# A change to a kernel

A Trainium2 kernel in raw Bass. Each change is traced through the code before it is run; then its result is given, and at the end why.

## The inputs

From the reference program:

~~~python
D_MODEL = 1024
BATCH = 1
SEQ = 1024
DEPTH = 1
N_META = 16
CHUNK = 64
GDN_HEADS = 8
GDN_DK = 128
GDN_DV = 128
GDN_CONV = 4
RET_HEADS = 4
RET_DK = 256
RET_DV = 256
D_FF = 2816
FFN_CONV = 3
ROPE_BASE = 10000.0
EPS = 1e-6
GDN_QK = GDN_HEADS * GDN_DK
GDN_V = GDN_HEADS * GDN_DV
RET_QK = RET_HEADS * RET_DK
RET_V = RET_HEADS * RET_DV
IN_WIDTHS = (GDN_QK, GDN_QK, GDN_V, GDN_V, GDN_HEADS, GDN_HEADS,
             RET_QK, RET_QK, RET_V, RET_V, D_MODEL, D_MODEL)
D_IN = sum(IN_WIDTHS)
SPLIT_IDX = tuple(int(i) for i in np.cumsum(IN_WIDTHS)[:-1])
kernel_name = 'hybrid_gdn_retention_convffn_meta'
_drawn_inputs = setup_inputs
def setup_inputs(seed: int = 0) -> dict:
    key = jax.random.key(seed)
    ks = jax.random.split(key, 16)
    f32 = jnp.float32
    nrm = lambda k, shape, s: jax.random.normal(k, shape, f32) * s
    dt = jnp.exp(jax.random.uniform(ks[6], (DEPTH, GDN_HEADS), f32, math.log(1e-3), math.log(1e-1)))
    return {
        'x': nrm(ks[0], (BATCH, SEQ, D_MODEL), 1.0),
        'meta': nrm(ks[1], (N_META, D_MODEL), 1.0),
        'norm1': 1.0 + nrm(ks[2], (DEPTH, D_MODEL), 0.02),
        'w_in': nrm(ks[3], (DEPTH, D_MODEL, D_IN), D_MODEL ** -0.5),
        'gdn_conv_w': nrm(ks[4], (DEPTH, GDN_CONV, 2 * GDN_QK + GDN_V), GDN_CONV ** -0.5),
        'gdn_a_log': jnp.log(jax.random.uniform(ks[5], (DEPTH, GDN_HEADS), f32, 1.0, 16.0)),
        'gdn_dt_bias': dt + jnp.log(-jnp.expm1(-dt)),
        'gdn_norm': 1.0 + nrm(ks[7], (DEPTH, GDN_DV), 0.02),
        'w_out': nrm(ks[8], (DEPTH, D_MODEL, D_MODEL), D_MODEL ** -0.5),
        'norm2': 1.0 + nrm(ks[9], (DEPTH, D_MODEL), 0.02),
        'w_ffn_up': nrm(ks[10], (DEPTH, D_MODEL, 2 * D_FF), D_MODEL ** -0.5),
        'ffn_conv_w': nrm(ks[11], (DEPTH, FFN_CONV, 2 * D_FF), FFN_CONV ** -0.5),
        'ffn_conv_b': nrm(ks[12], (DEPTH, 2 * D_FF), 0.02),
        'w_ffn_down': nrm(ks[13], (DEPTH, D_FF, D_MODEL), D_FF ** -0.5),
        'norm_f': 1.0 + nrm(ks[14], (D_MODEL,), 0.02),
    }
def setup_inputs(seed=0):
    import zlib
    import numpy as np
    out = dict(_drawn_inputs(seed))
    spreads = {}
    factors = {'norm1': 3.116, 'gdn_norm': 8.0, 'norm2': 10.973, 'ffn_conv_b': 22.117, 'norm_f': 23.601}
    for name, (base, spread) in spreads.items():
        noise = np.random.default_rng([zlib.crc32(name.encode()), seed]).standard_normal(out[name].shape)
        drawn = base * np.exp(spread * noise) if base else spread * noise
        out[name] = __import__('jax').numpy.asarray(drawn.astype(out[name].dtype))
    for name, factor in factors.items():
        out[name] = (out[name] * factor).astype(out[name].dtype)
    return out
~~~

## The kernel

This version passes the check below. Parts that the changes do not touch are left out, as marked.

~~~python
import math
from contextlib import ExitStack
import numpy as np
import concourse.bass as bass
from concourse import mybir
F32 = mybir.dt.float32
F32R = mybir.dt.float32r
ACT = mybir.ActivationFunctionType
ALU = mybir.AluOpType
AX = mybir.AxisListType
SB_BASE, SB_BYTES = 16512, 212832
P = 128
D = 1024
KC = D // P
SEQ = 1024
META = 16
CH = 128
NCH = 9
FRONT = 4
T = FRONT + META + SEQ
TW = NCH * CH
PAD = TW - META - SEQ
# ... lines 23 to 28 left out
FT = D_FF // P
GCONV = 4
FCONV = 3
# ... lines 32 to 35 left out
C_N = C_W // 3
H2 = 516
HP = H2 // 2
XPAD = 2 * H2 - C_W
# ... lines 40 to 49 left out
T_ROT, T_K, T_RV, T_Q, T_V, T_ZB, T_ZA, T_END = 0, 16, 24, 32, 40, 48, 64, 80
# ... lines 51 to 73 left out
C_L5 = C_BELOW + P
C_RDEC = C_L5 + 64
C_RROW = C_RDEC + RH * CH
# ... lines 77 to 86 stand in the diff
NBATCH = 3
B32 = 32
INV_STEPS = 2 + 2 * (B32 - 1)
Q_EPS = EPS * P * P
def shape_constants():
# ... lines 92 to 105 left out
    for h in range(RH):
        dec = np.where(upto, np.exp(np.minimum(i[None, :] - i[:, None], CH) * lg[h]), 0) * scale
        c[:, C_RDEC + CH * h:C_RDEC + CH * h + CH] = dec
        c[:, C_RROW + CH * h:C_RROW + CH * h + CH] = np.exp((i[None, :] + 1) * lg[h])
        c[:, C_RCOL + h] = np.exp((CH - 1 - i) * lg[h]) * scale
# ... lines 111 to 117 left out
def project_block(pe, psum, bank, wh, wl, xh, xl, k, col, n):
    for part, (w, x) in enumerate(((wh, xh), (wh, xl), (wl, xh))):
        for j in range(3):
            mm = pe.matmul(psum[:, bank + j, 0:n], w[:, k, :], x[:, k, col + n * j:col + n * j + n],
                           start=(k == 0 and part == 0), stop=(k == KC - 1 and part == 2))
    return mm
def project(pe, psum, bank, wh, wl, xh, xl, col, n, block_ready=None):
    for k in range(KC):
        if block_ready is not None:
            pe.wait_ge(block_ready, k + 1)
        mm = project_block(pe, psum, bank, wh, wl, xh, xl, k, col, n)
    return mm
def project_two(pe, psum, wh, wl, xh, xl, col, n, block_ready, done, bank=0, by=1):
    for k in range(KC):
        pe.wait_ge(block_ready, k + 1)
        for s in range(SLOTS):
            mm = project_block(pe, psum, bank + 3 * s, wh[s], wl[s], xh, xl, k, col, n)
            if k == KC - 1:
                mm.then_inc(done, by)
def front_plan():
    plan = []
    add = plan.append
    splits_at = {(T_RV - 2, 1): (T_RV,), (T_RV - 2, 2): (T_RV + 1,), (T_RV - 1, 0): (T_RV + 2,), (T_RV - 1, 1): (T_RV + 3,),
                 (T_RV, 0): (T_RV + 4,), (T_RV, 2): (T_RV + 5,), (T_RV + 3, 0): (T_RV + 6,), (T_RV + 3, 2): (T_RV + 7,)}
    loads_at = {(T_RV - 3, 1): (T_RV,), (T_RV - 3, 2): (T_RV + 1,), (T_RV - 2, 1): (T_RV + 2, T_RV + 3),
                (T_RV - 1, 1): (T_RV + 4,), (T_RV, 0): (T_RV + 5,), (T_RV, 2): (T_RV + 6,), (T_RV + 3, 0): (T_RV + 7,),
                (T_RV + 3, 2): (T_Q,)}
    def unit(t, j):
        add(("proj", t, j))
        if j == 0 and not T_RV - 1 <= t < T_Q - 1:
# ... lines 148 to 153 stand in the diff
        for n in loads_at.get((t, j), ()):
            add(("load", n))
    add(("intro",))
# ... lines 157 to 173 left out
    steps = {u: [] for u in range(96)}
    steps[3].append(("abp",))
    for n in range(3):
        steps[4 + 2 * n].append(("ab", n))
    for c in range(NCH):
        at = (28, 29, 31, 32, 34, 37, 40, 43, 46)[c]
        steps[at - 3].append(("m_load", c))
        steps[at].append(("mst", c))
# ... lines 182 to 187 stand in the diff
        steps[u].append(("tin", b))
        if b == 1:
            steps[u + 4].append(("comp", NCH - 1))
        j = 0
        while j < B32 - 1:
            u += 1
            n = min(B32 - 1 - j, 2 if u < 49 or u % 2 else 3)
            steps[u].append(("inv", b, j, j + n))
            j += n
        u += 5 if b == 0 else 1
        steps[u].append(("tout", b))
    steps[51].append(("r_load", 0))
    for c in range(NCH):
        at = 53 + 4 * c
        steps[at].append(("r_sc", c))
        steps[at].append(("r_trk", c))
        steps[at + 1].append(("r_trv", c))
        if c + 1 < NCH:
            steps[at + 1].append(("r_load", c + 1))
        steps[at + 2].append(("r_out", c))
        if c + 1 < NCH:
            steps[at + 2].append(("r_st", c, 0))
            steps[at + 3].append(("r_st", c, 1))
        steps[at + 3].append(("r_ss", c))
    steps[89] += [("dl_a", 0), ("dl_g", 0), ("dl_x", 0)]
# ... lines 213 to 323 left out
    after = 0
# ... lines 325 to 343 left out
def program(nc, io, sc, out):
    with ExitStack() as ctx:
# ... lines 346 to 354 left out
        psum = ctx.enter_context(nc.psum_tensor("a_psum", [P, 8, 512], F32))
        arena = ctx.enter_context(nc.sbuf_tensor("arena", [P, SB_BYTES // 4], F32))
        xh = sb("xh", [P, KC, T], F32R)
        xl = sb("xl", [P, KC, T], F32R)
# ... lines 359 to 368 left out
        fold = sb("fold", [P, B32])
# ... lines 370 to 373 left out
        ext = sb("ext", [P, 10 * 1024 + 512])
# ... lines 375 to 377 left out
        va = [sb(f"v_w4_{n}", [P, KC, 4 * P], F32R, over=place["y"] + 4 * row_bytes * n) for n in range(2)]
        vb1 = [wh2, wl2]
        vb2 = [sb(f"v_w2b_{n}", [P, KC, 2 * P], F32R, over=place["y"] + 2 * row_bytes * n) for n in range(2)]
        diag = sb("diag", [P, GH, P], over=place["o_hi"])
        rv_st = sb("rv_stage", [P, 2, 512], over=place["o_lo"])
# ... lines 383 to 432 left out
        def erow(at, n=1024):
            return tile8(ext[:, at:at + n])
        def brow(n):
            return tile8(post[n][:, 0:1024])
        def wr(t):
            return (erow(4096) if t in (1, T_RV, T_RV + 2) else erow(5120) if t in (2, T_RV + 1) else w_raw[:, :, :])
        def w_seen(t):
            if t in (1, T_RV, T_RV + 2):
                return w_in[1], 16 * (1, T_RV, T_RV + 2).index(t) + 16
            if t in (2, T_RV + 1):
                return w_in[2], 16 * (2, T_RV + 1).index(t) + 16
            return w_in[0], 16 * (1 if t == 0 else t - 1 if t < T_RV else t - 4)
        def w_parts(t):
            n = t - T_RV
            if 0 <= n < 4:
                return [x[:, :, P * n:P * n + P] for x in va]
            if 6 <= n < 8:
                return [x[:, :, P * (n - 6):P * (n - 6) + P] for x in vb2]
            return [wh[t % 2][:, :, :], wl[t % 2][:, :, :]]
        zero, rms = ext[:, 0:1024], ext[:, 6144:6144 + T]
# ... lines 453 to 459 stand in the diff
        r_in = erow(0, 2048)
        rS = ext[:, 3072:5120].rearrange("p (h a e) -> p h a e", h=RH, a=2)
        rsc = erow(5120, 512)
        mg, mk, md = (erow(0), erow(1024)), (erow(2048), erow(3072)), (brow(5), brow(6))
        comp, mb, xb, xc, xt = (ext[:, 5632 + 1024 * n:6656 + 1024 * n] for n in range(5))
# ... lines 465 to 467 left out
        dm5, dm6, dxe, dx, dxt = ext[:, 0:512], ext[64:128, 512:1024], ext[:, 1024:1536], ext[:, 1536:2048], (erow(2048), erow(3072))
# ... lines 469 to 471 left out
        vnew, S = erow(8192), erow(9216)
        dQ = ext[:, 10240:10496].rearrange("p (i c) -> p i c", c=64)
        dxc = [cst[:, C_RDEC + 512 * n:C_RDEC + 512 * n + 512].rearrange("p (a h s) -> p a h s", a=2, h=GH)
               for n in range(2)]
        consts_in, params_in, rope_in, zero_set, zero_done = (sem(n) for n in (
            "consts_in", "params_in", "rope_in", "zero_set", "zero_done"))
        x_in = [sem(f"x_in{n}") for n in range(5)]
        a_xsq, d_xss, pe_xss, rms_ready, normed, x_hi, x_split = (sem(n) for n in (
            "a_xsq", "d_xss", "pe_xss", "rms_ready", "normed", "x_hi", "x_split"))
# ... lines 481 to 485 left out
        rv_stored, rv_ld = ([sem(f"{n}{s}") for s in range(2)] for n in ("rv_stored", "rv_ld"))
        pe_ab, ab_step, rows_out, grow_stored, ab_tile = (sem(n) for n in (
# ... lines 488 to 501 left out
        d_vb, d_kt, kt_st, d_kd, pe_kS, d_R, pe_T, a_v, pe_o, a_os, d_osl, pe_su, d_S, pe_oss = (
            sem(n) for n in ("d_vb", "d_kt", "kt_st", "d_kd", "pe_kS", "d_R", "pe_T", "a_v", "pe_o", "a_os", "d_osl",
# ... lines 504 to 560 left out
        def two_banks(bank):
            return psum[:, bank:bank + 2, :].rearrange("p b c -> p (b c)")
# ... lines 563 to 593 left out
        def quad(mh, nh):
            at0 = XPAD + FCONV - 1 + 512 * nh
            return res[:, 4 * mh:4 * mh + 4, at0:at0 + 512]
        def out_cols(m, n):
            at0 = XPAD + FCONV - 1 + (512, 0, 256)[n]
# ... lines 599 to 610 left out
        def _(sp):
# ... lines 612 to 616 left out
            def store_turned(into, n, big, small, turned, count, done):
                sp.wait_ge(turned, count)
                for g in range(4):
                    at0 = P * n + B32 * g
                    sp.dma_start(into[1:NCH, :, at0:at0 + B32].rearrange("c (b p) s -> p (c b) s", p=B32),
                                 big[B32 * g:B32 * g + B32, :].rearrange("p (b s) -> p b s", s=B32)).then_inc(done, 16)
                    sp.dma_start(into[0, PAD:CH, at0:at0 + B32], small[B32 * g:B32 * g + META, :]).then_inc(done, 16)
            def stored_up_to(t):
                for n in range(2):
                    sp.wait_ge(stored[n], 16 * (8 + sum(1 for m in (*range(T_K, T_RV), *range(T_Q, T_V))
                                                        if m <= t and m % 2 == n)))
            for step in plan:
                kind, a = step[0], step[1:]
                if kind == "intro":
                    sp.dma_start(par[:, :], io["par"][:, 0:PAR_A]).then_inc(params_in, 16)
                    for k in range(KC):
                        if k < 2:
                            sp.dma_start(wr(k), io["w_in"][k]).then_inc(w_in[k], 16)
                        sp.dma_start(y[:, k, :], io["xT"][:, k, :]).then_inc(x_in[(k + 2) // 2 if k > 1 else k], 16)
                    sp.dma_start(cst[:, :], io["cst"]).then_inc(consts_in, 16)
                    sp.dma_start(wr(2), io["w_in"][2]).then_inc(w_in[2], 16)
                    sp.dma_start(ab_w, io["w_ab"]).then_inc(rope_in, 16)
# ... lines 639 to 642 left out
                    sp.dma_start(mix[:, :, 0:LEAD],
                                 row(zero[:, 0:LEAD]).broadcast_to((P, S_N, LEAD))).then_inc(zero_done, 16)
                    sp.dma_start(sc["vt"][0, 0:PAD, :], zero[0:PAD, :]).then_inc(zero_done, 16)
                    sp.dma_start(sc["kt"][0, 0:PAD, :], zero[0:PAD, :]).then_inc(zero_done, 16)
                    for n in ("rvt", "rkt"):
# ... lines 648 to 653 stand in the diff
                elif kind == "rope":
                    i = a[0]
                    store(0, S_RQ + 2 * i, d_rope, 6 * i + 4)
                    store(1, S_RQ + 2 * i + 1, d_rope, 6 * i + 6)
                elif kind == "rturn":
                    for n in range(2 * a[0] - 8, 2 * a[0] - 6):
# ... lines 660 to 674 stand in the diff
                elif kind == "silu":
                    t = a[0]
                    if t < T_V:
                        store(t, S_K + t - T_K if t < T_RV else S_Q + t - T_Q, a_silu, convs_before(t) + 1)
                elif kind == "kturn":
                    n = a[0] - T_K
                    store_turned(sc["kt"], n, kt, kt0, d_kt, 2 * n + 2, kt_st)
                elif kind == "vturn":
                    n = a[0] - T_V
                    store_turned(sc["vt"], n, vt, vt0, d_vt, 2 * n + 2, vt_st)
                elif kind == "r_load":
# ... lines 686 to 692 stand in the diff
                        sp.wait_ge(pe_rsc, c)
                        sp.wait_ge(p_rqd, c)
                    sp.dma_start(r_in, mix[:, S_RQ:S_RQ + 16, c * CH:c * CH + CH]).then_inc(r_ld, 16)
                    if c == 0:
                        for n in range(2):
                            sp.wait_ge(rv_stored[n], 16 * 12)
                        sp.wait_ge(units_done, 3 * T_Q)
# ... lines 700 to 702 left out
                    sp.dma_start(rvs[c % 2].rearrange("p h c -> p (h c)"), sc["rvt"][c]).then_inc(rv_ld[c % 2], 16)
# ... lines 704 to 707 left out
                elif kind == "r_ss":
                    c = a[0]
                    sp.wait_ge(d_ron, c + 1)
                    sp.dma_start(ob[:, :, c * CH:c * CH + CH], r_ost).then_inc(ob_st, 16)
                elif kind == "m_load":
                    c = a[0]
                    if c == 0:
                        stored_up_to(T_RV - 1)
                        sp.wait_ge(zero_done, 80)
# ... lines 717 to 723 left out
                    sp.dma_start(mk[c % 2], mix[:, S_K:S_K + 8, c * CH:c * CH + CH]).then_inc(mk_ld[c % 2], 16)
# ... lines 725 to 742 left out
                elif kind == "dl_a":
# ... lines 744 to 751 left out
                    sp.dma_start(dk[c % 2], mix[:, S_K:S_K + 8, c * CH:c * CH + CH]).then_inc(k_ld[c % 2], 16)
                    sp.dma_start(dq[c % 2], mix[:, S_Q:S_Q + 8, c * CH:c * CH + CH]).then_inc(q_ld[c % 2], 16)
# ... lines 754 to 776 left out
                elif kind == "dl_d":
# ... lines 778 to 782 left out
                    for odd in range(2):
                        for n in range(2):
                            rows_, to = slice(B32 * n, B32 * n + B32), slice(64 * odd + B32 * n, 64 * odd + B32 * n + B32)
                            sp.dma_start(dx[to, :, to], sc["x"][c // BATCH, rows_, 256 * (c % BATCH):256 * (c % BATCH) + 256]
                                         .rearrange("p (i q s) -> p q i s", q=2, s=B32)[:, odd, :, :]).then_inc(db_ld, 16)
                elif kind == "dl_k":
# ... lines 789 to 791 left out
                    elif c == 0:
                        sp.wait_ge(kt_st, 16 * 8 * KC)
# ... lines 794 to 803 left out
                elif kind == "on":
                    c = a[0]
                    sp.wait_ge(d_on, c + 1)
                    sp.dma_start(oa[:, :, c * CH:c * CH + CH], o_ro).then_inc(oa_st, 16)
# ... lines 808 to 923 left out
            for n in range(3):
                at0, w = ((512, 512), (0, 256), (256, 256))[n]
                for m in range(KC):
                    sp.wait_ge(out_d, KC * n + m + 1)
                    sp.dma_start(out[m * P:m * P + P, at0:at0 + w], out_cols(m, n)).then_inc(out_st, 16)
            sp.wait_ge(out_st, 16 * 3 * KC)
        @block.tensor
        def _(pe):
            def turn(src, bank):
                for h in range(8):
                    mm = pe.transpose(psum[:, bank + h // 4, (h % 4) * P:(h % 4) * P + P], src[:, h, :], ident)
                return mm
            for step in plan:
                kind, a = step[0], step[1:]
                if kind == "proj":
                    t, j = a
                    u = 3 * t + j
# ... lines 941 to 956 stand in the diff
                        pe.wait_ge(w_lo, t + 1)
                    if u in (6, 7):
                        pe.wait_ge(rms_ready, 3)
                    else:
                        pe.wait_ge(evac, 3 * T_K - 3 if t == T_K + 1 and j < 2 else u - 1)
                    at0, n = third_columns(t, j)
                    for k in range(KC):
                        for part, (w, x) in enumerate(((wh[t % 2], xh), (wh[t % 2], xl), (wl[t % 2], xh))):
                            mm = pe.matmul(psum[:, u % 2, 0:n], w[:, k, :], x[:, k, at0:at0 + n],
                                           start=(k == 0 and part == 0), stop=(k == KC - 1 and part == 2))
                    mm.then_inc(units_done, 1)
                elif kind == "proj3":
                    t = a[0]
                    pe.wait_ge(w_lo, t + 1)
                    for k in range(KC):
                        if t == T_K:
                            pe.wait_ge(x_split, KC + k + 1)
                        mm = project_block(pe, psum, 2 + 3 * (t - T_K + 1), wh[t % 2], wl[t % 2], xh, xl, k, 0, N3)
# ... lines 975 to 977 left out
                elif kind == "intro":
                    pe.wait_ge(w_lo, 1)
                    def first_two(s, ks):
                        for k in ks:
                            pe.wait_ge(x_split, k + 1)
                            mm = project_block(pe, psum, 2 + 3 * s, wh[s], wl[s], xh, xl, k, 0, N3)
# ... lines 984 to 992 left out
                    pe.wait_ge(d_xss, KC - 1)
                    for bank, at0, c0, c1 in XSS:
# ... lines 995 to 1003 stand in the diff
                        for n in range(2):
                            for g in range(4):
                                mm = pe.matmul(psum[B32 * g:B32 * g + B32, 2 + j, 0:N3], ab_w[:, 2 * g + n, :],
                                               y[:, 2 * g + n, N3 * j:N3 * j + N3], start=(n == 0), stop=(n == 1))
                    mm.then_inc(ab_tile, 1)
# ... lines 1009 to 1015 stand in the diff
                        mm.then_inc(pe_ab, 1)
                    elif a[0] == 1:
# ... lines 1018 to 1024 left out
                elif kind == "r_sc":
# ... lines 1026 to 1028 left out
                    pe.wait_ge(rows_out, 1)
# ... lines 1030 to 1232 left out
            for i in range(NPAIR):
                for n in product_order(i):
# ... lines 1235 to 1247 left out
                    hi, lo = u_high[i % 2][:, n, :, :], quarter_low(i, n)
# ... lines 1249 to 1255 left out
            def down_step(q, m, c0=0, n=512):
                p, k = q // KH, q % KH
                w, x = q % DW, q % DA
                hi, lo = (y[w][:, m * P:m * P + P] for y in (dw_high, dw_low))
# ... lines 1260 to 1305 left out
        def _(act):
# ... lines 1307 to 1312 left out
            def split_high(t):
                act.wait_ge(*w_seen(t))
# ... lines 1315 to 1318 left out
                elif T_RV + 6 <= t < T_Q:
                    act.wait_ge(units_done, RV_B)
                elif t >= 2:
                    act.wait_ge(units_done, 3 * (t - 2) + 3)
                act.activation(w_parts(t)[0], wr(t), ACT.Copy).then_inc(w_hi, 1)
            def y_highs(n):
# ... lines 1325 to 1327 left out
                act.activation(y_hi[:, n - 8, :], acc[:, 0:C_W], ACT.Copy).then_inc(y_high, 1)
            for step in plan:
                kind, a = step[0], step[1:]
                if kind == "intro":
# ... lines 1332 to 1346 left out
                    def first_two(s):
                        act.wait_ge(units_done, 3 * s + 3)
                        act.activation(raw[s][:, :].rearrange("p (b c) -> p b c", b=3),
                                       psum[:, 2 + 3 * s:5 + 3 * s, 0:N3], ACT.Copy).then_inc(evac, 3)
                    act.wait_ge(pe_xss, 1)
                    for bank, at0, c0, c1 in XSS:
                        act.activation(rms[:, c0:c1], psum[:, bank, at0:at0 + c1 - c0], ACT.Ln, bias=eps,
# ... lines 1354 to 1361 left out
                elif kind == "proj":
# ... lines 1363 to 1365 left out
                    at0, n = third_columns(t, j)
                    src = psum[:, u % 2, 0:n]
                    if t < T_K:
                        if j == 0:
                            act.wait_ge(d_rope, 6 * (t // 2) - (3 if t % 2 == 0 else 1))
                        dst = raw[t % 2][:, at0:at0 + n]
# ... lines 1372 to 1381 stand in the diff
                                act.wait_ge(d_rope, 48)
                            else:
                                act.wait_ge(d_conv, 4 * (convs_before(t) - 1))
                        dst = raw[t % 2][:, at0:at0 + n]
                    else:
# ... lines 1387 to 1392 left out
                        dst = raw[t % 2][:, C_N * j:C_N * j + C_N]
                    act.activation(dst, src, ACT.Copy).then_inc(evac, 1)
                elif kind == "proj3":
                    t = a[0]
                    if t < T_K:
                        for k in range(KC):
                            act.wait_ge(normed, k + 1)
# ... lines 1400 to 1403 left out
                            act.activation(xh[:, k, :], y[:, k, :], ACT.Copy).then_inc(x_hi, 1)
                        act.wait_ge(d_rope, 6 * (t // 2) - 1)
                        act.activation(raw[t % 2][:, :].rearrange("p (b c) -> p b c", b=3), psum[:, 2:5, 0:N3],
                                       ACT.Copy).then_inc(evac, 3)
                    else:
                        act.wait_ge(d_rope, 48)
                        act.wait_ge(units_done, 3 * t + 3)
# ... lines 1411 to 1419 stand in the diff
                    if a[0] == 0:
                        act.wait_ge(ab_step, 1)
                        act.activation(gtmp[:, :, GH:2 * GH], turned[:, :, GH:2 * GH], ACT.Exp,
# ... lines 1423 to 1436 left out
                    else:
                        act.wait_ge(pe_ab, 3)
                        act.activation(grows[:, :], psum[0:NCH * GH, 7, 288:416], ACT.Copy).then_inc(rows_out, 1)
                elif kind == "silu":
# ... lines 1441 to 1452 left out
                    act.activation(st[t % 2][:, FRONT:T], acc[:, 0:T - FRONT], ACT.Silu).then_inc(a_silu, 1)
                elif kind == "r_out":
# ... lines 1455 to 1457 left out
                    act.activation(r_osq.rearrange("p h c -> p (h c)"), two_banks(4), ACT.Square).then_inc(a_ros, 1)
                    act.wait_ge(d_ros, 2 * c + 1)
                    act.activation(o_hi[:, 0:4, :], r_osq[:, 0::2, :], ACT.Copy).then_inc(a_ros, 1)
# ... lines 1461 to 1471 left out
                    act.wait_ge(p_prep, 2 * c + 2)
                    act.activation(md[c % 2], md[c % 2], ACT.Exp, scale=-1.0).then_inc(a_dn, 1)
                elif kind == "comp":
# ... lines 1475 to 1480 stand in the diff
                        act.activation(into[rows_, :, c % BATCH, :], md[c % 2][rows_, :, rows_].rearrange("p h s -> p s h"),
                                       ACT.Copy).then_inc(a_comp, 1)
                elif kind == "nk":
# ... lines 1484 to 1495 left out
                elif kind == "l6q":
                    c = a[0]
                    act.wait_ge(pe_lev, lev(c, 3))
                    act.activation(dQ[:, :, :], psum[:, 5, 0:256].rearrange("p (i c) -> p i c", c=64), ACT.Copy,
                                   scale=-1.0).then_inc(a_q6, 1)
                elif kind == "tr":
                    c = a[0]
                    for g in range(2):
# ... lines 1504 to 1506 left out
                        act.activation(vnew[:, heads(g), :], four(6 + g), ACT.Copy).then_inc(a_v, 1)
                elif kind == "o":
# ... lines 1509 to 1514 left out
                    for g in range(2):
                        act.wait_ge(d_z, 2 * c + g + 1)
                        act.activation(o_hi[:, heads(g), :], o_sq[c % 2][:, heads(g), :], ACT.Copy).then_inc(a_os, 1)
# ... lines 1518 to 1552 left out
            def quarter_high(i, n):
# ... lines 1554 to 1556 left out
                act.activation(u_high[i % 2][:, n, :, :], quarter(i, n), ACT.Copy).then_inc(w_hi, 1)
# ... lines 1558 to 1564 left out
            def first_tap(j, s):
                if j < J0:
                    act.wait_ge(f_evac, 2 * j + s + 1)
                    src = u_out[s][:, 0:SEQ]
                else:
# ... lines 1570 to 1572 left out
                    src = u_out[s][:, XPAD:XPAD + SEQ]
# ... lines 1574 to 1588 left out
                at0 = j + FT * s
                act.activation(acc_of(j, s), src, ACT.Identity,
                               bias=par2[:, PAR_FB - PAR_FCONV + at0:PAR_FB - PAR_FCONV + at0 + 1],
                               scale=par2[:, at0:at0 + 1]).then_inc(tap0, 1)
# ... lines 1593 to 1595 left out
            def x_part_high(n):
# ... lines 1597 to 1602 left out
                act.activation(x_high[n][:, :, :], x_sum[n], ACT.Copy).then_inc(x2_hi, 1)
# ... lines 1604 to 1620 left out
            def down_high(q):
                act.wait_ge(dn_in[q % DIN], 32 * (q // DIN + 1))
                act.activation(dw_high[q % DW][:, :], dw_raw[q % DW][:, :], ACT.Copy).then_inc(w_hi, 1)
                act.activation(da_high[q % DA][:, :], da_raw[q % DA][:, :], ACT.Copy).then_inc(da_hi, 1)
            for i in range(NPAIR):
# ... lines 1626 to 1634 left out
                act.activation(pieces(u_one[:, :]), region(i, 0), ACT.Copy).then_inc(c11, 1)
# ... lines 1636 to 1647 left out
                act.activation(pieces(u_out[0][:, 0:H2]), region(i, 0), ACT.Copy).then_inc(c11, 1)
# ... lines 1649 to 1663 left out
            for q in range(DEARLY, NDOWN):
                if q == KH + 4:
                    act.wait_ge(d_bank, 1)
                    act.activation(d_one[:, :, :], psum[:, 0:4, :], ACT.Copy).then_inc(c11, 1)
# ... lines 1668 to 1685 left out
        def _(dve):
            def split_low(t):
                dve.wait_ge(w_hi, split_index(t))
                hi, lo = w_parts(t)
                dve.tensor_tensor(lo, wr(t), hi.bitcast(F32), ALU.subtract).then_inc(w_lo, 1)
# ... lines 1691 to 1694 left out
            for step in plan:
# ... lines 1696 to 1716 left out
                elif kind == "split":
                    if a[0] >= 3:
                        split_low(a[0])
                    if a[0] in (5, 7, 9, 11):
                        for k in range(a[0] - 5, a[0] - 3):
                            dve.wait_ge(x_split, k + 1)
                            dve.wait_ge(a_xsq, k + 1)
                            dve.scalar_tensor_tensor(out=y[:, k, :], in0=y[:, k, :],
                                                     scalar=par[:, PAR_N1 + k:PAR_N1 + k + 1], in1=rms, op0=ALU.mult,
                                                     op1=ALU.mult).then_inc(normed, 1)
                elif kind == "rope":
# ... lines 1728 to 1743 left out
                    dve.wait_ge(d_rope, 6 * i + 4)
                    dve.tensor_tensor(acc[:, :], raw[1][:, :], cos, ALU.mult).then_inc(d_rope, 1)
                    dve.wait_ge(d_rope, 6 * i + 5)
# ... lines 1747 to 1757 stand in the diff
                        dve.wait_ge(x_hi, KC + k + 1)
                        dve.wait_ge(normed, k + 1)
                        dve.tensor_tensor(xl[:, k, :], y[:, k, :], xh[:, k, :].bitcast(F32),
                                          ALU.subtract).then_inc(x_split, 1)
                elif kind == "rturn":
# ... lines 1763 to 1765 left out
                    for e in range(2):
                        dve.transpose(rt[e], st[e][:, FRONT + META:T]).then_inc(d_rt, 1)
                        dve.transpose(rt0[e], st[e][:, FRONT:FRONT + B32]).then_inc(d_rt, 1)
                elif kind == "conv":
                    t = a[0]
                    q = convs_before(t)
                    tile = t - T_K + 8 if t < T_RV else t - T_Q if t < T_V else t - T_V + 16
                    n = T - FRONT
# ... lines 1774 to 1784 left out
                elif kind == "ab":
                    turned = psum[:, 7, 0:NCH * 2 * GH].rearrange("p (c g) -> p c g", c=NCH)
                    if a[0] == 0:
# ... lines 1788 to 1804 left out
                        dve.memset(gates[0:PAD, 0, LOG_G], 0.0).then_inc(ab_step, 1)
# ... lines 1806 to 1881 left out
                elif kind == "tin":
                    b = a[0]
                    dve.wait_ge(a_comp, 4 * min(NCH, BATCH * (b + 1)))
                    dve.wait_ge(p_inv, INV_STEPS * b)
# ... lines 1886 to 1891 stand in the diff
                                  ).then_inc(d_tout, 1)
                    dve.transpose(xt.rearrange("p (g r) -> p r g", r=B32), xbv).then_inc(d_tout, 1)
                elif kind == "dec":
# ... lines 1895 to 1900 left out
                    dve.tensor_tensor(at[c % 2], dg, col(gcum[:, c * GH:c * GH + GH]).broadcast_to((P, GH, CH)),
                                      ALU.subtract).then_inc(d_dec, 1)
                    dve.wait_ge(d_dec, 2 * c + 1)
                    dve.tensor_tensor(at[c % 2], at[c % 2], row(const(C_UPTO, P)).broadcast_to((P, GH, CH)),
# ... lines 1905 to 1918 left out
                elif kind == "l5r":
# ... lines 1920 to 1928 left out
                    for odd in range(2):
                        at0 = 64 * odd
# ... lines 1931 to 1939 left out
                elif kind == "kturn":
# ... lines 1941 to 1946 left out
                    dve.wait_ge(kt_st, 16 * 8 * n)
                    dve.transpose(kt, st[t % 2][:, FRONT + META:T]).then_inc(d_kt, 1)
                    dve.transpose(kt0, st[t % 2][:, FRONT:FRONT + B32]).then_inc(d_kt, 1)
                elif kind == "vturn":
# ... lines 1951 to 1957 left out
                    dve.transpose(vt, st[t % 2][:, FRONT + META:T]).then_inc(d_vt, 1)
                    dve.transpose(vt0, st[t % 2][:, FRONT:FRONT + B32]).then_inc(d_vt, 1)
# ... lines 1960 to 2081 left out
            def taps(j, s):
                for k in range(1, FCONV):
# ... lines 2084 to 2087 left out
                    at0, c0 = j + FT * s + 2 * FT * k, k if j < J0 else k + XPAD
# ... lines 2089 to 2287 left out
        def _(pool):
# ... lines 2289 to 2294 left out
            for step in plan:
# ... lines 2296 to 2320 left out
                elif kind == "r_sc" and a[0]:
# ... lines 2322 to 2324 left out
                    pool.tensor_tensor(rqd.rearrange("p (h a) c -> p h a c", a=2),
                                       r_in[:, 0:8, :].rearrange("p (h a) c -> p h a c", a=2),
                                       const(C_RROW, RH * CH).rearrange("p (h o c) -> p h o c", h=RH, o=1).broadcast_to(
                                           (P, RH, 2, CH)), ALU.mult).then_inc(p_rqd, 1)
                elif kind == "r_sc":
                    pool.sem_inc(p_rqd, 1)
                elif kind == "inv":
                    b, j0, j1 = a
                    if j0 == 0:
                        pool.wait_ge(units_done, RV_B)
# ... lines 2335 to 2339 left out
                    for j in range(j0, j1):
                        rows_, cols_ = B32 - 1 - j, j + 1
# ... lines 2342 to 2408 left out
def layer(nc, io, out):
    sc = {
        "mix": nc.dram_tensor("mix_scratch", (S_N, P, TW), F32, kind="Internal").ap(),
        "oa": nc.dram_tensor("oa_scratch", (GH, P, TW), F32, kind="Internal").ap(),
        "ob": nc.dram_tensor("ob_scratch", (GH, P, TW), F32, kind="Internal").ap(),
        "hres": nc.dram_tensor("residual_scratch", (KC, P, SEQ), F32, kind="Internal").ap(),
        "act": nc.dram_tensor("act_scratch", (FT, P, SEQ), F32, kind="Internal").ap(),
        "ws": nc.dram_tensor("down_sums", (4, KH, P, 512), F32, kind="Internal").ap(),
        "ts": nc.dram_tensor("act_sums", (4, KH, P, 512), F32, kind="Internal").ap(),
        "yb": nc.dram_tensor("yb_scratch", (GH, P, C_W), F32, kind="Internal").ap(),
        "rvt": nc.dram_tensor("rvt_scratch", (NCH, P, D), F32, kind="Internal").ap(),
        "vt": nc.dram_tensor("vt_scratch", (NCH, P, D), F32, kind="Internal").ap(),
        "rkt": nc.dram_tensor("rkt_scratch", (NCH, P, D), F32, kind="Internal").ap(),
        "kt": nc.dram_tensor("kt_scratch", (NCH, P, D), F32, kind="Internal").ap(),
        "grow": nc.dram_tensor("grow_scratch", (NCH * GH, P), F32, kind="Internal").ap(),
        "m": nc.dram_tensor("m_scratch", (NCH, P, GH, P), F32, kind="Internal").ap(),
        "x": nc.dram_tensor("x_scratch", (NBATCH, P, 1024), F32, kind="Internal").ap(),
        "xt": nc.dram_tensor("xt_scratch", (NBATCH, P, 1024), F32, kind="Internal").ap(),
# ... lines 2427 to 2469 left out
~~~

## The check

Each version is built for the chip and then run in the instruction-level simulator with its race detector on. The run must end, and the outputs must be finite and agree with the reference within bounds. A version can fail by a data race, a semaphore race, a deadlock, NaN or inf, wrong values, a read of memory that it has not written, or a refusal by the build. The simulator fills memory that was never written with NaN and refuses most reads of bytes that still belong to an earlier tile.

## Change 1, to the kernel above

~~~diff
--- before.py
+++ after.py
@@ -77,10 +77,8 @@
 C_RCOL = C_RROW + RH * CH
 C_BLK = C_RCOL + RH
 C_W_ALL = C_BLK + 4
-RV_STEPS = ([(0, 512, (c,)) for c in range(9)]
-            + [(512, 256, c) for c in ((0,), (1,), (2, 3), (4, 5), (6,), (7,), (8,))]
-            + [(768, 256, c) for c in ((0,), (1,), (2,), (3, 4), (5,), (6,), (7,), (8,))])
-RV_A, RV_B, RV_C = 3 * T_RV, 3 * T_RV + 9, 3 * T_RV + 16
+RV_STEPS = [(at0, n, c) for at0, n in ((0, 512), (512, 256), (768, 256)) for c in range(1, 9)]
+RV_A, RV_B, RV_C = 3 * T_RV, 3 * T_RV + 8, 3 * T_RV + 16
 S_RQ, S_RV, S_K, S_Q, S_V = 0, 16, 24, 32, 40
 S_N = 48
 BATCH = 4
@@ -148,6 +146,7 @@
             add(("split", t + 1))
         for n in splits_at.get((t, j), ()):
             add(("split", n))
+            add(("rv0", n - T_RV))
     def weights(t, j):
         if j == 0 and not T_RV - 2 <= t < T_Q - 1:
             add(("load", t + 2))
@@ -182,6 +181,8 @@
         steps[at + 1].append(("mstore", c))
         if c < NCH - 1:
             steps[at + 1].append(("comp", c))
+    steps[36].append(("rv0_parts",))
+    steps[37].append(("rv0_sum",))
     steps[50].append(("nk",))
     u = 34
     for b in range(NBATCH):
@@ -453,7 +454,9 @@
         grows = ext[0:NCH * GH, 3200:3328]
         rope = ext[:, 1024:1024 + 2 * T].rearrange("p (a t) -> p a t", a=2)
         abT = y[:, 0:2, :].rearrange("p k t -> p (k t)")[:, 0:TW]
-        ab_w = ext[:, 3328:3328 + KC * B32].rearrange("p (k g) -> p k g", k=KC)
+        ab_w, x_meta = (ext[:, at0:at0 + KC * B32].rearrange("p (k g) -> p k g", k=KC) for at0 in (3328, 3584))
+        rv0_parts, rv0 = ext[:, 8704:9728], ext[:, 9728:10752]
+        AB_DONE = 5
         rkds, rqd, r_osq, r_ro, r_ost = (yrow(0), yrow(7)), *(yrow(n) for n in (2, 3, 4, 5))
         rvs = (yrow(1), erow(2048))
         xtmp = y[:, 6, 0:256]
@@ -648,6 +651,8 @@
                         sp.dma_start(sc[n][0, 0:PAD, :], zero[0:PAD, :]).then_inc(zero_done, 16)
                 elif kind == "load":
                     t = a[0]
+                    if T_RV + 2 <= t <= T_Q and t != T_RV + 3:
+                        sp.wait_ge(ab_tile, AB_DONE + (1 if t == T_RV + 2 else t - T_RV))
                     sp.wait_ge(w_lo, 1 if t == 3 else 3 if t in (T_RV, T_RV + 1) else T_RV + 1 if t == T_RV + 2 else
                                T_RV if t == T_RV + 3 else t)
                     sp.dma_start(wr(t), weights_of(t)).then_inc(w_seen(t)[0], 16)
@@ -660,15 +665,12 @@
                         store_turned(sc["rkt"], n, rt[n % 2], rt0[n % 2], d_rt, 2 * n + 2, rt_st)
                 elif kind == "rvstore":
                     u = a[0]
-                    at0, n, chunks = RV_STEPS[u - RV_A]
+                    at0, n, c = RV_STEPS[u - RV_A]
                     sp.wait_ge(evac, u + 1)
-                    if len(chunks) == 1:
-                        c, rows_ = chunks[0], META if chunks[0] == 0 else CH
-                        sp.dma_start(sc["rvt"][c, CH - rows_:CH, at0:at0 + n], rv_st[0:rows_, u % 2, 0:n]
-                                     ).then_inc(rv_stored[u % 2], 16)
-                    else:
-                        sp.dma_start(sc["rvt"][chunks[0]:chunks[0] + 2, :, at0:at0 + n].rearrange("c p n -> p c n"),
-                                     rv_st[:, u % 2, :].rearrange("p (c n) -> p c n", c=2)).then_inc(rv_stored[u % 2], 16)
+                    sp.dma_start(sc["rvt"][c, :, at0:at0 + n], rv_st[:, u % 2, 0:n]).then_inc(rv_stored[u % 2], 16)
+                elif kind == "rv0_sum":
+                    sp.wait_ge(ab_tile, AB_DONE + 11)
+                    sp.dma_start(sc["rvt"][0, PAD:CH, :], rv0[0:META, :]).then_inc(zero_done, 16)
                 elif kind == "ab" and a[0] == 2:
                     sp.wait_ge(rows_out, 1)
                     sp.dma_start(sc["grow"], grows[:, :]).then_inc(grow_stored, 16)
@@ -686,7 +688,7 @@
                     c = a[0]
                     if c == 0:
                         stored_up_to(T_Q - 1)
-                        sp.wait_ge(zero_done, 80)
+                        sp.wait_ge(zero_done, 96)
                         sp.wait_ge(pe_kk, 2 * NCH)
                         sp.wait_ge(p_prep, 2 * NCH)
                     else:
@@ -941,16 +943,14 @@
                     if T_RV <= t < T_Q:
                         pe.wait_ge(w_lo, T_RV + (4 if u < RV_B else 6 if u < RV_C else 8))
                         pe.wait_ge(evac, u - 1)
-                        at0, n, chunks = RV_STEPS[u - RV_A]
-                        for i, c in enumerate(chunks):
-                            rows_ = META if c == 0 else CH
-                            x0 = FRONT if c == 0 else FRONT + META + CH * (c - 1)
-                            for k in range(KC):
-                                hi, lo = ((x[:, k, :] for x in va) if u < RV_B else (x[:, :, k, :] for x in vb1)
-                                          if u < RV_C else (x[:, k, :] for x in vb2))
-                                for part, (w, x) in enumerate(((hi, xh), (hi, xl), (lo, xh))):
-                                    mm = pe.matmul(psum[0:rows_, u % 2, n * i:n * i + n], x[:, k, x0:x0 + rows_], w,
-                                                   start=(k == 0 and part == 0), stop=(k == KC - 1 and part == 2))
+                        at0, n, c = RV_STEPS[u - RV_A]
+                        x0 = FRONT + META + CH * (c - 1)
+                        for k in range(KC):
+                            hi, lo = ((x[:, k, :] for x in va) if u < RV_B else (x[:, :, k, :] for x in vb1)
+                                      if u < RV_C else (x[:, k, :] for x in vb2))
+                            for part, (w, x) in enumerate(((hi, xh), (hi, xl), (lo, xh))):
+                                mm = pe.matmul(psum[:, u % 2, 0:n], x[:, k, x0:x0 + CH], w,
+                                               start=(k == 0 and part == 0), stop=(k == KC - 1 and part == 2))
                         mm.then_inc(units_done, 1)
                         continue
                     if j == 0:
@@ -995,9 +995,25 @@
                         mm = pe.matmul(psum[:, bank, at0:at0 + c1 - c0], ones, post[4][:, c0:c1], start=True, stop=True)
                     mm.then_inc(pe_xss, 1)
                     first_two(1, range(KC // 2, KC))
+                elif kind == "rv0":
+                    n = a[0]
+                    pe.wait_ge(*w_seen(T_RV + n))
+                    if n == 4:
+                        pe.wait_ge(rows_out, 1)
+                    for i in range(2):
+                        for g in range(4):
+                            mm = pe.matmul(psum[B32 * g:B32 * g + B32, 6 + n // 4, P * (n % 4):P * (n % 4) + P],
+                                           x_meta[:, 2 * g + i, :], wr(T_RV + n)[:, 2 * g + i, :], start=(i == 0), stop=(i == 1))
+                    mm.then_inc(ab_tile, 1)
+                elif kind == "rv0_sum":
+                    pe.wait_ge(ab_tile, AB_DONE + 9)
+                    for b in range(2):
+                        mm = pe.matmul(psum[0:META, 6 + b, :], fold[:, 0:META], rv0_parts[:, 512 * b:512 * b + 512], start=True,
+                                       stop=True)
+                    mm.then_inc(ab_tile, 1)
                 elif kind == "abp":
                     pe.wait_ge(rope_in, 32)
-                    pe.wait_ge(ab_tile, 1)
+                    pe.wait_ge(ab_tile, 2)
                     pe.wait_ge(normed, KC)
                     pe.wait_ge(evac, 3 * T_K)
                     for j in range(3):
@@ -1009,7 +1025,7 @@
                 elif kind == "ab":
                     if a[0] == 0:
                         pe.wait_ge(evac, 3 * T_K + 3)
-                        pe.wait_ge(ab_tile, 4)
+                        pe.wait_ge(ab_tile, AB_DONE)
                         for c in range(NCH):
                             mm = pe.matmul(psum[:, 7, c * 2 * GH:(c + 1) * 2 * GH], abT[:, c * CH:c * CH + CH],
                                            fold[:, 0:2 * GH], start=True, stop=True)
@@ -1372,10 +1388,8 @@
                     elif T_RV <= t < T_Q:
                         if u >= RV_A + 2:
                             act.wait_ge(rv_stored[u % 2], 16 * ((u - RV_A) // 2))
-                        n, rows_ = RV_STEPS[u - RV_A][1] * len(RV_STEPS[u - RV_A][2]), CH
-                        if RV_STEPS[u - RV_A][2] == (0,):
-                            rows_ = META
-                        dst, src = rv_st[0:rows_, u % 2, 0:n], psum[0:rows_, u % 2, 0:n]
+                        n = RV_STEPS[u - RV_A][1]
+                        dst, src = rv_st[:, u % 2, 0:n], psum[:, u % 2, 0:n]
                     elif t < T_ZB:
                         if j == 0:
                             if t - T_K < 2:
@@ -1411,9 +1425,16 @@
                         act.activation(raw[t % 2][:, :].rearrange("p (b c) -> p b c", b=3), psum[:, 5:8, 0:N3],
                                        ACT.Copy).then_inc(evac, 3)
                 elif kind == "abp":
-                    act.wait_ge(ab_tile, 2)
+                    act.wait_ge(ab_tile, 3)
                     act.activation(abT[:, LEAD:TW].rearrange("p (b c) -> p b c", b=3), psum[:, 2:5, 0:N3],
                                    ACT.Copy).then_inc(ab_tile, 1)
+                elif kind == "rv0_parts":
+                    act.wait_ge(ab_tile, AB_DONE + 8)
+                    act.wait_ge(kt_st, 16 * 8 * KC)
+                    act.activation(rv0_parts, two_banks(6), ACT.Copy).then_inc(ab_tile, 1)
+                elif kind == "rv0_sum":
+                    act.wait_ge(ab_tile, AB_DONE + 10)
+                    act.activation(rv0[0:META, :], two_banks(6)[0:META, :], ACT.Copy).then_inc(ab_tile, 1)
                 elif kind == "ab":
                     table(LNEXP)
                     turned = psum[:, 7, 0:NCH * 2 * GH].rearrange("p (c g) -> p c g", c=NCH)
@@ -1475,6 +1496,8 @@
                     c = a[0]
                     act.wait_ge(d_m, 2 * c + 2)
                     act.wait_ge(d_tin, c // BATCH)
+                    if c == 0:
+                        act.wait_ge(ab_tile, AB_DONE + 2)
                     into = comp.rearrange("p (s a h) -> p s a h", s=B32, a=BATCH)
                     for b in range(4):
                         rows_ = slice(B32 * b, B32 * b + B32)
@@ -1747,11 +1770,13 @@
                     dve.wait_ge(stored[1], 16 * i)
                     dve.tensor_tensor(st[1][:, :], acc[:, :], spare[1][:, :], ALU.add).then_inc(d_rope, 1)
                 elif kind == "abw":
+                    dve.wait_ge(normed, KC)
+                    dve.tensor_copy(x_meta, y[:, :, FRONT:FRONT + B32]).then_inc(ab_tile, 1)
                     dve.wait_ge(consts_in, 16)
                     dve.tensor_reduce(fold[:, :], ident.rearrange("p (b g) -> p g b", g=B32), AX.X,
                                       ALU.add).then_inc(ab_tile, 1)
                 elif kind == "abp":
-                    dve.wait_ge(ab_tile, 2)
+                    dve.wait_ge(ab_tile, 3)
                     dve.memset(abT[:, 0:LEAD], 0.0).then_inc(ab_tile, 1)
                 elif kind == "proj3" and a[0] < T_K:
                     for k in range(KC):
@@ -1886,6 +1911,8 @@
                     dve.transpose(mb, comp).then_inc(d_tin, 1)
                 elif kind == "tout":
                     b = a[0]
+                    if b == 0:
+                        dve.wait_ge(zero_done, 96)
                     dve.wait_ge(p_inv, INV_STEPS * (b + 1))
                     dve.wait_ge(x_st, 32 * b)
                     dve.transpose(xc.rearrange("p (g s) -> p s g", s=B32), xb.rearrange("p (r s) -> p s r", s=B32)
~~~

### Trace

1. The diff in order.
 - `RV_STEPS`: now 3×8 = 24 entries, one chunk c = 1..8 each, with `RV_B` = 80 and `RV_C` = 88.
 - `front_plan`: `("rv0", n - T_RV)` after each RV split, `rv0_parts` at step 36, `rv0_sum` at step 37.
 - Buffers: `x_meta` = `ext` 3584:3840, `rv0_parts` = 8704:9728, `rv0` = 9728:10752, `AB_DONE = 5`.
 - SP: loads wait on `ab_tile`; `rvstore` is simplified; there is a new `rvt[0]` store; `r_load` waits `zero_done` 96.
 - PE: RV unit loop simplified; `rv0` uses banks 6 and 7; `rv0_sum`; `ab_tile` thresholds move up by one.
 - ACT: evacuation simplified; two new copies; a wait in `comp`; the `abp` threshold moves.
 - DVE: `x_meta` copy in `abw`, the `abp` threshold, and a wait in `tout`.

2. Units. `T_RV` = 24 and `T_Q` = 32, so u runs 72..95 and `RV_STEPS[u - RV_A]` runs 0..23. u=72 is (0,512,1), u=80 is (512,256,1), u=95 is (768,256,8). For c=8, x0 = 4+16+896 = 916 and 916+128 = 1044 = T, so the slice is in bounds. Stores alternate `rv_st[:, u % 2]`, 12 per parity, which matches `16 * 12`. The largest width is 512, one bank. This closes.

3. `ab_tile` counts. DVE `abw` gives 1 (`x_meta`) and 2 (`fold`). PE `abp` waits 2 and gives 3. ACT and DVE each wait 3 and together give 5. PE `ab` 0 waits 5, and every `rv0` follows it on PE, giving 6..13. `rv0_parts` waits 13 and gives 14; PE `rv0_sum` waits 14 and gives 15; ACT waits 15 and gives 16; SP waits 16. The two concurrent increments, 4 and 5, are met by no intermediate wait. This closes.

4. Deadlock on loads? (22,1) emits `rv0` 0, and the load of T_RV+2 waits 6, which `rv0` 0 supplies. T_RV+4 at (23,1) waits 9, supplied by `rv0` 3 at the same unit. T_RV+5 at (24,0) waits 10, T_RV+6 at (24,2) waits 11, T_RV+7 at (27,0) waits 12, T_Q at (27,2) waits 13. Each is supplied no later than its own unit, and each `rv0` needs a weight loaded at an earlier unit. No cycle appears. The same waits keep a raw weight buffer from being reloaded under PE. T_RV+1 sits in `erow(5120)`, which `comp` (5632 up) reuses; ACT now waits `AB_DONE + 2`, which covers `rv0` 0 and 1.

5. Arithmetic of `rv0`. For g = 0..3, K blocks 2g and 2g+1 go to partitions 32g..32g+31 in columns of bank 6 or 7. The Trainium skill's PSUM page states that a `first_mm` clears bits and not data over bank × quadrant; earlier column groups there are already finished, so their sums survive. `fold` has 1 where p % 32 == g, so `rv0_sum` adds the four partials. Rows 0..15 go to `rvt[0, PAD:CH]`, with PAD = 112, which is 16 rows. Operands are F32, and ACT reads PSUM into SBUF. This is legal and correct if `x_meta` holds its values throughout. Whether `mst` uses banks 6 or 7 is in lines left out, so no finding rests on it.

6. How long must `x_meta` live? It is written once, in `abw`, and read by all eight `rv0` steps. Step numbers start at tile `T_K` = 16: 96 steps cover tiles 16..47, so step = 3·(t−16)+j. This agrees with the `inv` wait on `RV_B` = unit 80, i.e. through step 31, and with `u = 34` for the first batch. From `splits_at`: `rv0` 0 at (22,1) = step 19, 1 at 20, 2 at 21, 3 at 22, 4 at (24,0) = 24, 5 at (24,2) = 26, 6 at (27,0) = 33, 7 at (27,2) = 35.

7. Does anything else write `ext` 3584:3840 before step 35? `rope` ends at 1024+2088 = 3112, `grows` is 3200:3328 and `ab_w` 3328:3584, all clear of it. But `mk` is `(erow(2048), erow(3072))`, and `erow` takes 1024 columns, so `mk[1]` is `ext` 3072:4096 and contains all of `x_meta`. SP fills it with `sp.dma_start(mk[c % 2], mix[:, S_K:S_K + 8, ...])`, 8×128 columns on all partitions.

8. Dates of those loads: `steps[at - 3].append(("m_load", c))` with at = 29, 32, 37 for c = 1, 3, 5 gives steps 26, 29, 34. Thus `mk[1]` is overwritten at steps 26, 29 and 34, while `rv0` 6 reads at 33 and `rv0` 7 at 35. The overlap is real.

9. Can ordering save it? For c=5 at step 34, SP has last passed the load of T_RV+7, which waits `AB_DONE + 7` = `rv0` 6. Its next `ab_tile` wait, `AB_DONE + 8` for T_Q, is at step 35, after the DMA. PE before `rv0` 7 waits only `w_seen(31)`, the weight load issued before that DMA, and its own queue; chunk 5's `mst` is at step 37. Lines 717-723, part of the `m_load` guards, are left out, but the diff leaves them untouched, so they cannot name the new `ab_tile` counts. Recycling `mk[1]` needs only chunk 3's reader, at step 32. Nothing printed orders the chunk 5 write with the `rv0` 7 read.

10. Even with a lucky schedule, `x_meta` has been replaced by keys of chunks 1 and 3 before `rv0` 6, so the last two column blocks of the meta rows' retention values would be wrong. The overwriting is visible in values as well as in ordering.

11. Remaining places. `xc` (8704) and `xt` (9728) reuse `rv0_parts` and `rv0`; `tout` 0 waits `zero_done` 96, which follows the `rvt[0]` store. ACT waits `kt_st` before writing 8704 up. `m_load` c=0 waits `zero_done` 80, and the sixth increment is issued later by the same SP queue. These close.

12. Weighing: the certain fault is the 256 columns of `x_meta` lying inside `mk[1]`. The SP DMA for chunk 5 and the PE read in `rv0` 7 have no order between them, so the race detector should stop the run before the wrong meta values reach a comparison. Forecast: a data race in SBUF, with wrong values as the underlying second symptom.

Verdict before the run: it fails with a data race (chance of passing: 4 in 100).

### Result

The version failed with a data race.

~~~text
RaceCondition: Single-core race (core 0)
WRITE(ext_70) without proper synchronization with prior op READ(ext_70) which is PE instruction #1880, but this WRITE is only synchronized with PE instructions through #1855. The current op is SDMA packets on HWDGE queue of SP (qSPDynamicHW) engines 0,1,2,3,4,5,6,7,8,9,10,11,12,13,14,15 (#199 on engine 0).
Prior Instruction I-3948 :  PE Matmult wait:S[f1_w_in0]>=400 out=[dt.float32@a_psum_set+3712:[[4096, 32], [1, 128]]] in=[dt.float32@w_raw_51_set:[[1024, 128], [1, 128]], dt.float32@ext_70_set+3584:[[10752, 128], [1, 32]]] start_tensor_calc=True stop_tensor_calc=False tile_size=(128, 32) tile_position=(0, 0) 
Current Instruction I-448 :  SP DMACopy out=[dt.float32@ext_70_set+3072:[[10752, 128], [128, 8], [1, 128]]] in=[dt.float32@mix_scratch_set+3539072:[[1152, 128], [147456, 8], [1, 128]]] queue=qSPDynamicHW mode=Copy oob_is_err=True cce_op=AluOpType.bypass single_packet=False ant_dge_precooked=True  update:S[f1_mk_ld1]+=16
~~~

## Trying a fix

Steps 7 and 8 found it: `x_meta` lies inside `mk[1]`. The SP DMA (`ext` 3072, `mk_ld1`) is chunk 1's load at step 26; the PE read (`ext` 3584, `w_in0` 400) is `rv0` 5. Waiting cannot preserve eight reads; `xh` and `xl` stay intact and hold this operand.

~~~diff
--- before.py
+++ after.py
@@ -455,7 +455,7 @@
         rope = ext[:, 1024:1024 + 2 * T].rearrange("p (a t) -> p a t", a=2)
         abT = y[:, 0:2, :].rearrange("p k t -> p (k t)")[:, 0:TW]
-        ab_w, x_meta = (ext[:, at0:at0 + KC * B32].rearrange("p (k g) -> p k g", k=KC) for at0 in (3328, 3584))
+        ab_w = ext[:, 3328:3328 + KC * B32].rearrange("p (k g) -> p k g", k=KC)
         rv0_parts, rv0 = ext[:, 8704:9728], ext[:, 9728:10752]
-        AB_DONE = 5
+        AB_DONE = 4
         rkds, rqd, r_osq, r_ro, r_ost = (yrow(0), yrow(7)), *(yrow(n) for n in (2, 3, 4, 5))
         rvs = (yrow(1), erow(2048))
@@ -1001,8 +1001,10 @@
                     if n == 4:
                         pe.wait_ge(rows_out, 1)
-                    for i in range(2):
+                    for i in range(4):
                         for g in range(4):
+                            k, x = 2 * g + i // 2, (xh, xl)[i % 2]
                             mm = pe.matmul(psum[B32 * g:B32 * g + B32, 6 + n // 4, P * (n % 4):P * (n % 4) + P],
-                                           x_meta[:, 2 * g + i, :], wr(T_RV + n)[:, 2 * g + i, :], start=(i == 0), stop=(i == 1))
+                                           x[:, k, FRONT:FRONT + B32].bitcast(F32), wr(T_RV + n)[:, k, :],
+                                           start=(i == 0), stop=(i == 3))
                     mm.then_inc(ab_tile, 1)
                 elif kind == "rv0_sum":
@@ -1014,5 +1016,5 @@
                 elif kind == "abp":
                     pe.wait_ge(rope_in, 32)
-                    pe.wait_ge(ab_tile, 2)
+                    pe.wait_ge(ab_tile, 1)
                     pe.wait_ge(normed, KC)
                     pe.wait_ge(evac, 3 * T_K)
@@ -1426,5 +1428,5 @@
                                        ACT.Copy).then_inc(evac, 3)
                 elif kind == "abp":
-                    act.wait_ge(ab_tile, 3)
+                    act.wait_ge(ab_tile, 2)
                     act.activation(abT[:, LEAD:TW].rearrange("p (b c) -> p b c", b=3), psum[:, 2:5, 0:N3],
                                    ACT.Copy).then_inc(ab_tile, 1)
@@ -1771,11 +1773,9 @@
                     dve.tensor_tensor(st[1][:, :], acc[:, :], spare[1][:, :], ALU.add).then_inc(d_rope, 1)
                 elif kind == "abw":
-                    dve.wait_ge(normed, KC)
-                    dve.tensor_copy(x_meta, y[:, :, FRONT:FRONT + B32]).then_inc(ab_tile, 1)
                     dve.wait_ge(consts_in, 16)
                     dve.tensor_reduce(fold[:, :], ident.rearrange("p (b g) -> p g b", g=B32), AX.X,
                                       ALU.add).then_inc(ab_tile, 1)
                 elif kind == "abp":
-                    dve.wait_ge(ab_tile, 3)
+                    dve.wait_ge(ab_tile, 2)
                     dve.memset(abT[:, 0:LEAD], 0.0).then_inc(ab_tile, 1)
                 elif kind == "proj3" and a[0] < T_K:
~~~

PE already waited for all sixteen `x_split` counts at `T_K`, and later projections still read `xh` and `xl`, so `rv0` has ordered, lasting operands. Their sum replaces the copied value. Without that copy, `ab_tile` falls by one: 4 before `rv0`, 12 after it, 15 at the store. The remaining risk is a hidden conflict in banks 6 and 7 or in `ext` 8704:10752, likely avoided by the change's waits. A pass is favoured. Chance of passing: 77 in 100.

The patched version passed the check.

The pass confirms that `rv0` may read `xh` and `xl` and that the lower `ab_tile` counts fit; the patched version was not run on a chip. The patch cures the fault and adds no order. It gives up the `x_meta` copy and doubles the matmuls of each `rv0` step from 8 to 16. No run tested the renumbered waits alone. Moving `x_meta` to columns that no other view uses in that time would cure it too, but the printed code does not show which are free.

## Why change 1 failed

A view in a shared buffer has to keep its values until its last read, and any rewriting has to be ordered after that read. Before the change `ab_w` also lay inside `mk[1]`, but `abp` read it at step 3. The last `ab_tile` wait that SP passed before chunk 1's load, 10, covers only `rv0` 4. The load of `T_RV + 6` in the same step waits for 11, which covers `rv0` 5, but the message shows that this wait does not precede the DMA: the write is ordered after PE only through #1855. A chip would meet the same fault: the Trainium skill's architecture page calls unsynchronised access to the same memory a real hazard.

The trace in hindsight. The overlap in step 7 and the dates in step 8 decided it.

Step 12 builds the stop on "The SP DMA for chunk 5 and the PE read in `rv0` 7". The race that stopped the run is between chunk 1 and `rv0` 5, both at step 26, a pair that steps 8 and 9 never tested although both dates can be read from steps 6 and 8.

Step 10, "the last two column blocks", holds for the lucky schedule it names; on another schedule `rv0` 5 is exposed as well.

Step 9 rested partly on the left-out `m_load` guards. The failing run shows that they do not order chunk 1 after `rv0` 5; it stopped before it could judge the chunk 5 pair. The wrong values of step 12 were never observed, and the patched version agrees with the reference.

To carry over. When a new view is carved out of a shared buffer, compare its columns with every other view of that buffer over its whole life, up to its last read. Where a writer's first load falls in the same plan step as a read, look for the wait between those two before moving to later pairs.
